# A change to a kernel

A Trainium2 kernel in Tile for eight cores. Each change is traced through the code before it is run; then its result is given, and at the end why.

## The inputs

From the reference program:

~~~python
D_MODEL = 2048
BATCH = 1
SEQ = 256
DEPTH = 2
N_MIXERS = 2
GRID_W = 64
NORM_EPS = 1e-6
MLSTM_HEADS = 4
MLSTM_V_DIM = D_MODEL // MLSTM_HEADS
MLSTM_QK_DIM = MLSTM_V_DIM // 2
MLSTM_CHUNK = 128
MLSTM_F_BIAS_LO = 3.0
MLSTM_F_BIAS_HI = 6.0
MLSTM_IN = 2 * MLSTM_HEADS * MLSTM_QK_DIM + 2 * MLSTM_HEADS * MLSTM_V_DIM + 4 * MLSTM_HEADS
ATTN_HEAD_DIM = 128
ATTN_Q_HEADS = D_MODEL // ATTN_HEAD_DIM
ATTN_KV_HEADS = 4
ATTN_GROUPS = ATTN_Q_HEADS // ATTN_KV_HEADS
ATTN_Q_BLOCK = 128
ROPE_THETA = 10000.0
ATTN_IN = (ATTN_Q_HEADS + 2 * ATTN_KV_HEADS) * ATTN_HEAD_DIM
PEER_HEADS = 8
PEER_N_KEYS = 128
PEER_EXPERTS = PEER_N_KEYS ** 2
PEER_TOPK = 16
PEER_QUERY_DIM = 256
PEER_HALF = PEER_QUERY_DIM // 2
PEER_TOKEN_BLOCK = 128
PEER_V_SCALE = PEER_HEADS ** -0.5
kernel_name = "hybrid_mlstm_axialgqa_peer_encoder"
_drawn_inputs = setup_float32
def setup_float32(seed: int = 0) -> dict:
    key = jax.random.key(0)
    ks = jax.random.split(key, 17)
    n_a = (DEPTH + N_MIXERS - 1) // N_MIXERS
    n_b = DEPTH // N_MIXERS
    f32 = jnp.float32
    nrm = lambda k, shape, scale: jax.random.normal(k, shape, f32) * scale
    gain = lambda k, shape: 1.0 + 0.05 * jax.random.normal(k, shape, f32)
    nq = ATTN_Q_HEADS * ATTN_HEAD_DIM
    f_bias = jnp.linspace(MLSTM_F_BIAS_LO, MLSTM_F_BIAS_HI, MLSTM_HEADS, dtype=f32)
    base = jnp.array([0.0, 1.0, 0.0, 1.0], f32)[:, None] * f_bias[None, :]
    return {
        'x': nrm(ks[0], (BATCH, SEQ, D_MODEL), 1.0),
        'ln_mix': gain(ks[1], (DEPTH, D_MODEL)),
        'ln_ffn': gain(ks[2], (DEPTH, D_MODEL)),
        'mlstm_w_in': nrm(ks[3], (n_a, D_MODEL, MLSTM_IN), D_MODEL ** -0.5),
        'mlstm_gate_bias': base[None] + nrm(ks[4], (n_a, 4, MLSTM_HEADS), 0.1),
        'mlstm_head_norm': gain(ks[5], (n_a, MLSTM_HEADS, MLSTM_V_DIM)),
        'mlstm_w_out': nrm(ks[6], (n_a, MLSTM_HEADS * MLSTM_V_DIM, D_MODEL), (MLSTM_HEADS * MLSTM_V_DIM) ** -0.5),
        'attn_w_in': nrm(ks[7], (n_b, D_MODEL, ATTN_IN), D_MODEL ** -0.5),
        'attn_q_norm': gain(ks[8], (n_b, ATTN_HEAD_DIM)),
        'attn_k_norm': gain(ks[9], (n_b, ATTN_HEAD_DIM)),
        'attn_w_out': nrm(ks[10], (n_b, nq, D_MODEL), nq ** -0.5),
        'peer_wq': nrm(ks[11], (DEPTH, D_MODEL, PEER_HEADS * PEER_QUERY_DIM), D_MODEL ** -0.5),
        'peer_k1': nrm(ks[12], (DEPTH, PEER_N_KEYS, PEER_HALF), PEER_HALF ** -0.5),
        'peer_k2': nrm(ks[13], (DEPTH, PEER_N_KEYS, PEER_HALF), PEER_HALF ** -0.5),
        'peer_u': nrm(ks[14], (DEPTH, PEER_EXPERTS, D_MODEL), D_MODEL ** -0.5),
        'peer_v': nrm(ks[15], (DEPTH, PEER_EXPERTS, D_MODEL), PEER_V_SCALE),
    }
def setup_float32(seed=0):
    import zlib
    import numpy as np
    out = dict(_drawn_inputs(seed))
    spreads = {}
    factors = {'attn_q_norm': 4.857, 'attn_k_norm': 4.643}
    for name, (base, spread) in spreads.items():
        noise = np.random.default_rng([zlib.crc32(name.encode()), seed]).standard_normal(out[name].shape)
        drawn = base * np.exp(spread * noise) if base else spread * noise
        out[name] = __import__('jax').numpy.asarray(drawn.astype(out[name].dtype))
    for name, factor in factors.items():
        out[name] = (out[name] * factor).astype(out[name].dtype)
    return out
def setup_inputs():
    return {k: jnp.asarray(v).astype(jnp.bfloat16) for k, v in setup_float32(0).items()}
~~~

## The kernel

This version passes the check below. Parts that the changes do not touch are left out, as marked.

~~~python
import numpy as np
import concourse.bass as bass
import concourse.tile as tile
from concourse import mybir
from concourse.masks import make_identity
AF = mybir.ActivationFunctionType
ALU = mybir.AluOpType
AX = mybir.AxisListType
BF = mybir.dt.bfloat16
F32 = mybir.dt.float32
F16 = mybir.dt.float16
I32 = mybir.dt.int32
ALLG = [list(range(8))]
EPS = 1e-6
ENG = {mybir.EngineType.PE, mybir.EngineType.Activation, mybir.EngineType.DVE, mybir.EngineType.Pool, mybir.EngineType.SP}
SH8 = ("core_a", "core_b", "hbm")
GROUPS = [(0, 1, 16, 0), (1, 1, 8, 16), (2, 1, 5, 24), (3, 1, 4, 29), (4, 1, 3, 33), (5, 3, 2, 36), (8, 8, 1, 42)]
NC = 50
NSLOT = 12
def input_shard_spec():
    return {
        "mlstm_head_norm": (None, ("core_a", "core_b"), "hbm"),
        "peer_wq": (None, None, SH8),
        "peer_u": (None, SH8, None),
        "peer_v": (None, SH8, None),
    }
def kernel(tc, ins, outs):
    nc = tc.nc
    K(tc, nc, ins, outs[0]).run()
class Carve:
    def __init__(self, pool, tag, bufs, kb=4):
        self.pool, self.tag, self.bufs, self.size = pool, tag, bufs, kb * 1024
        self.left, self.cur = 0, None
    def tile(self, shape, dt, **kw):
        size = 2 if dt in (BF, F16) else 4
        n = 1
        for d in shape[1:]:
            n *= d
        nb = (n * size + 31) // 32 * 32
        if nb > self.left:
            self.cur = self.pool.tile([128, self.size // 2], BF, tag=self.tag, bufs=self.bufs, name="carve")
            self.left = self.size
        o = (self.size - self.left) // 2
        self.left -= nb
        v = self.cur[0:shape[0], o:o + n * size // 2]
        if dt != BF:
            v = v.bitcast(dt)
        if len(shape) > 2:
            names = ["a", "b", "c", "d"][:len(shape) - 1]
            v = v.rearrange("p (%s) -> p %s" % (" ".join(names), " ".join(names)),
                            **{m: d for m, d in zip(names[1:], shape[2:])})
        return v
class K:
    def __init__(self, tc, nc, ins, out):
        self.tc, self.nc, self.ins, self.out = tc, nc, ins, out
        self.fq = []
        self.ugate = self.uhold = None
    def run(self):
        tc = self.tc
        with (
            tc.sbuf_pool(name="cst", bufs=1) as self.cst,
            tc.sbuf_pool(name="wk", bufs=1) as self.wk,
            tc.sbuf_pool(name="slab", bufs=1) as self.slab,
            tc.psum_pool(name="ps", bufs=1) as self.pp,
            tc.manual_schedule(engines=ENG),
        ):
            self.body()
    def mm(self):
        return self.pp.tile([128, 512], F32, tag="mm", bufs=4, name="mm")
    def gp(self):
        return self.pp.tile([128, 512], F32, tag="g", bufs=2, name="gps")
    def trp(self, shape, dt=F32):
        return self.pp.tile(shape, dt, tag="tr", bufs=2, name="tr")
    def slot(self, shape, dt=BF, name="slot"):
        return self.slab.tile(shape, dt, tag="slot", bufs=NSLOT, name=name)
    def sm(self, n, name, bufs=2):
        return self.wk.tile([128, n], F32, tag=name, bufs=bufs, name=name)
    def bcast(self, dst, src, pattern):
        tc = self.tc
        with tc.collective(replica_groups=ALLG, shared_outs=[dst], sems=1) as cc:
            (recv,) = cc.sems
            kw = dict(repeat=pattern) if pattern[0] == "R" and "(S" not in pattern else dict(rearrange=pattern)
            inc = cc.remote_dma_broadcast_einops(dst, src, remote_sem=recv, **kw)
            cc.wait_inc(recv, inc, acquire=[dst])
    def ag(self, dst, src):
        self.bcast(dst.bitcast(I32), src.bitcast(I32), "R p f -> S p R f")
    def a2a(self, dst, src):
        self.bcast(dst, src, "R p (S f) -> S p R f")
    def rsqrt(self, out, ss, n, scale=None, mix=()):
        mix = list(mix)
        go = lambda: mix and mix.pop(0)()
        v = self.nc.vector
        cols = out.shape[-1]
        x = self.sm(4, "rq_x")[:, 0:cols]
        y = self.sm(4, "rq_y")[:, 0:cols]
        t = self.sm(4, "rq_t")[:, 0:cols]
        v.tensor_scalar(x, ss, -0.5 / n if scale is None else scale, -0.5 * EPS, op0=ALU.mult, op1=ALU.add)
        go()
        v.tensor_scalar(y.bitcast(I32), x.bitcast(I32), -0.5, 0x5F3759DF - 2 ** 22 - 2 ** 30, op0=ALU.mult, op1=ALU.add)
        go()
        for it in range(2):
            if cols == 1:
                v.scalar_tensor_tensor(t, in0=y, scalar=y, in1=x, op0=ALU.mult, op1=ALU.mult)
            else:
                v.tensor_tensor(t, y, y, op=ALU.mult)
                go()
                v.tensor_tensor(t, t, x, op=ALU.mult)
                go()
            v.scalar_tensor_tensor(out if it == 1 else y, in0=t, scalar=1.5, in1=y, op0=ALU.add, op1=ALU.mult)
    def split_hl(self, hi, lo, ps, g=None):
        nc = self.nc
        nc.scalar.activation(hi, ps, AF.Copy, scale=1.0 if g is None else g)
        nc.vector.scalar_tensor_tensor(lo, in0=ps, scalar=1.0 if g is None else g, in1=hi, op0=ALU.mult, op1=ALU.subtract)
    def busy(self, n):
        t = self.mm()
        for _ in range(n):
            self.nc.tensor.matmul(t[:], lhsT=self.idb[:], rhs=self.iorep[:, 0:32, :].rearrange("p a b -> p (a b)"), start=True, stop=True)
    def fill(self, n):
        for _ in range(n):
            if self.fq:
                self.fq.pop(0)()
    def consts(self):
        nc, cst, ins = self.nc, self.cst, self.ins
# ... lines 124 to 126 left out
        self.x = self.wk.tile([128, 2, 2048], BF, tag="ge", name="x")
# ... lines 128 to 130 left out
        gr = cst.tile([16, 128], BF, name="gr")
        nc.sync.dma_start(out=gr[0:16, :], in_=ins["ln_mix"][0].rearrange("(k p) -> k p", p=128))
        self.idb = cst.tile([128, 128], BF, name="idb")
        make_identity(nc, self.idb[:])
        self.idf = cst.tile([128, 128], F32, name="idf")
        make_identity(nc, self.idf[:])
        self.gr = gr
        self.gcol = cst.tile([128, 22], F32, name="gcol")
        self.warm = cst.tile([128, 1], F32, name="warm")
        self.eps = cst.tile([128, 1], F32, name="eps")
        nc.gpsimd.memset(self.eps[:], EPS)
        self.zrow = cst.tile([2, 256], F32, name="zrow")
        nc.gpsimd.memset(self.zrow[:], 0.0)
        self.nsel = cst.tile([2, 2, 128], F32, name="nsel")
        nc.gpsimd.memset(self.nsel[:], -1.0)
        nc.gpsimd.affine_select(self.nsel[:], self.nsel[:], pattern=[[1, 2], [0, 128]], base=0, channel_multiplier=-1,
                                compare_op=ALU.is_equal, fill=0.0)
        cv = self.cv_un = Carve(self.wk, "ev", 2, 5)
        self.trif = cv.tile([128, 256], F32, name="trif")
        nc.gpsimd.memset(self.trif[:], 1.0)
        nc.gpsimd.affine_select(self.trif[:], self.trif[:], pattern=[[1, 256]], base=0, channel_multiplier=-1,
                                compare_op=ALU.is_ge, fill=0.0)
        self.trib = cv.tile([128, 256], F32, name="trib")
        nc.gpsimd.memset(self.trib[:], 1.0)
        nc.gpsimd.affine_select(self.trib[:], self.trib[:], pattern=[[-1, 256]], base=128, channel_multiplier=1,
                                compare_op=ALU.is_ge, fill=0.0)
    def consts_pool(self):
        nc, cst = self.nc, self.cst
        self.iorep = cst.tile([128, 128, 16], BF, name="iorep")
        nc.gpsimd.iota(self.iorep[:], pattern=[[1, 128], [0, 16]], base=0, channel_multiplier=0,
                       allow_small_or_imprecise_dtypes=True)
        self.jrev = cst.tile([128, 128], I32, name="jrev")
        nc.gpsimd.iota(self.jrev[:], pattern=[[-1, 128]], base=127, channel_multiplier=0)
        self.crev = cst.tile([128, NC], I32, name="crev")
        nc.gpsimd.iota(self.crev[:], pattern=[[-1, NC]], base=63, channel_multiplier=0)
    def gain_loads(self):
        nc, ins = self.nc, self.ins
        self.gown = self.cst.tile([3, 256], BF, name="gown")
        for row, nm, L in ((0, "ln_ffn", 0), (1, "ln_mix", 1), (2, "ln_ffn", 1)):
            src = ins[nm][L].rearrange("(p r c) -> r p c", p=4, r=8)
            nc.sync.dma_start(out=self.gown[row:row + 1, :].rearrange("o (p c) -> o p c", p=4), in_=src[bass.ds(self.pid_s, 1)])
    def key_loads(self):
        self.kn = []
        for L in range(2):
            for h, nm in enumerate(("peer_k1", "peer_k2")):
                kn = self.wk.tile([128, 128], BF, name=f"kn{L}{h}")
                self.nc.sync.dma_start(out=kn[:], in_=self.ins[nm][L])
                self.kn.append(kn)
    def consts2(self):
# ... lines 180 to 184 left out
        self.aiota = cst.tile([128, 16, 32], BF, name="aiota")
# ... lines 186 to 188 left out
        for L in range(2):
            kt = cst.tile([128, 2, 128], BF, name=f"kT{L}")
# ... lines 191 to 195 left out
        self.idh = cst.tile([128, 128], F16, name="idh")
        nc.vector.tensor_copy(self.idh[:], self.idb[:])
    def load_wout(self, src, name, eng=None, pid=None, t=None, gate=None):
        if t is None:
            t = self.slot([128, 16, 256], name=name)
        v = src.rearrange("(k q) (p r c) -> q k p r c", q=128, p=4, r=8)
        for p in range(4):
            ld = (eng or self.nc.sync).dma_start(out=t[:, :, p * 64:(p + 1) * 64],
                                   in_=v[:, :, p, bass.ds(self.pid_s if pid is None else pid, 1), :].rearrange("q k o c -> q k (o c)"))
            if gate is not None and p == 0:
                self.after(ld, gate)
        return t
    def load_perm(self, t, src, eng=None, whole=False):
        v = src.rearrange("(p r d j) c -> p d r j c", p=4, r=8, j=2)
        for p in range(4):
            o = t[p * 32:(p + 1) * 32].rearrange("q (r j) c -> q r j c", j=2)
            if whole:
                (eng or self.nc.sync).dma_start(out=o, in_=v[p])
                continue
            for j in range(2):
                self.nc.sync.dma_start(out=o[:, :, j, :], in_=v[p][:, :, j, :])
    def load_wq(self, L, eng=None):
        t = self.slot([128, 16, 256], name="wq")
        self.load_perm(t, self.ins["peer_wq"][L], eng, whole=True)
        return t
    def u_load(self, L, i):
        un = self.slab.tile([128, 8, 512], BF, tag="un", bufs=2, name="un")
        gate, self.ugate = self.ugate, None
        v = self.ins["peer_u"][L, i * 256:(i + 1) * 256, :].rearrange("(g e) (p c) -> p e g c", e=32, p=4)
        for p in range(4):
            ld = self.nc.sync.dma_start(out=un[p * 32:(p + 1) * 32], in_=v[p])
            if gate is not None and p == 0:
                self.after(ld, gate)
        return un
    def u_start(self, L, n=8):
        self.ut = [None] * n
        uns = [None] * n
        def load(i):
            uns[i] = self.u_load(L, i)
        def piece(i, q):
            def f():
                if q == 0:
                    self.ut[i] = self.slot([128, 8, 256, 2], name="ut")
                for g in (2 * q, 2 * q + 1):
                    self.nc.vector.transpose(self.ut[i][:].rearrange("p r e j -> p r (e j)").bitcast(F32)[:, :, g * 32:g * 32 + 32],
                                             uns[i][:, g, :].bitcast(F32).rearrange("p (r d) -> p r d", r=8))
                if q == 3 and i + 2 < n:
                    if self.uhold is None:
                        load(i + 2)
                    else:
                        self.uhold.append(lambda: load(i + 2))
            return f
# ... lines 248 to 250 left out
    def u_lhs(self, ut, i, b):
        return ut[i // 2][:, b // 2, (i % 2) * 128:(i % 2) * 128 + 128, b % 2]
    def after(self, inst, dep):
        self.tc.add_manual_dep(
            inst.ins, dep.ins.name,
            mybir.DependencyInfo(mybir.DependencyClass.Sync, mybir.DependencyReason.DATA), reason="pacing")
    def load_v(self, L, i, gate=None):
        vt = self.slot([128, 2, 2048], name="vt")
        v = self.ins["peer_v"][L, i * 256:(i + 1) * 256, :].rearrange("(h p) d -> p h d", p=128)
        for h in range(2):
            ld = self.nc.sync.dma_start(out=vt[:, h, :], in_=v[:, h, :])
            if gate is not None:
                self.after(ld, gate)
        return vt
    def share(self, xc, grow, prev=None):
        nc, wk = self.nc, self.wk
        xs = xc
        n = 512 if prev is None else 256
        pay = wk.tile([128, 514], BF, tag="pay", bufs=2, name="pay")
        if prev is not None:
            xs = wk.tile([128, 256], F32, tag="xs", bufs=2, name="xs")
            nc.vector.tensor_scalar(xs[:], xc[:], prev, None, op0=ALU.mult)
        tp = [self.trp([128, 128]) for _ in range(2)]
        sq = wk.tile([128, 256], BF, tag="sq", bufs=2, name="sq")
        nc.scalar.activation(sq[:], xc[:], AF.Square, accum_out=pay[:, n:n + 2].bitcast(F32))
        xv = xs[:].rearrange("t (j c) -> t j c", j=2)
        for j in range(2):
            nc.tensor.transpose(tp[j][:], xv[:, j, :], self.idf[:])
        for j in range(2):
            g = self.gcol[:, grow + j:grow + j + 1]
            if prev is None:
                self.split_hl(pay[:, j * 128:(j + 1) * 128], pay[:, 256 + j * 128:256 + (j + 1) * 128], tp[j][:], g)
            elif j == 0:
                nc.vector.tensor_scalar(pay[:, 0:128].bitcast(F16), tp[0][:], g, None, op0=ALU.mult)
            else:
                nc.scalar.activation(pay[:, 128:256].bitcast(F16), tp[1][:], AF.Copy, scale=g)
        ev = wk.tile([128, 8, n + 2], BF, tag="ev", bufs=2, name="ev")
        self.ag(ev[:], pay[:, 0:n + 2])
        return ev
    def rms(self, ev, inv_prev=None):
        nc = self.nc
        n = ev.shape[-1] - 2
        ss = self.sm(1, "ss")
        self.gate = nc.vector.tensor_reduce(ss[:], ev[:, :, n:n + 2].bitcast(F32).rearrange("p r o -> p (r o)"), axis=AX.X, op=ALU.add)
        rstd = self.sm(1, "rstd", 4)
        self.rsqrt(rstd[:], ss[:], 2048.0)
        if inv_prev is None:
            return rstd, rstd
        rel = self.sm(1, "rel", 4)
        nc.vector.tensor_tensor(rel[:], inv_prev[:], rstd[:], op=ALU.mult)
        return rstd, rel
    def inverse(self, rstd):
        r = self.sm(1, "inv", 4)
        self.nc.vector.reciprocal(r[:], rstd[:])
        return r
    def peer(self, L, evs, wq, vt, early_loads, late_loads, hooks, after_tile, inv_prev=(None, None)):
        nc, wk = self.nc, self.wk
        hl = L == 0
        ut = self.ut
        xdt = BF if hl else F16
        xn = wk.tile([128, 16, 256], xdt, tag="xn", name="xn")
        nparts = 2 if hl else 1
        qTs, rels, rstds, scs = [], [], [], []
        cv = Carve(wk, "B", 3)
        part = lambda a, n, b: (evs[a][:, b // 2, n * 256 + (b % 2) * 128:n * 256 + (b % 2) * 128 + 128]
                                if hl else evs[a][:, b // 2, (b % 2) * 128:(b % 2) * 128 + 128].bitcast(F16))
        tk = [None, None]
        for a in range(2):
# ... lines 319 to 333 left out
            qT = [wk.tile([128, 256], xdt, tag=f"qT{n}", bufs=2, name="qT") for n in range(nparts)]
            if hl:
                self.split_hl(qT[0][:], qT[1][:], qp[:, 0:256])
            else:
                nc.scalar.copy(qT[0][:], qp[:, 0:256])
            sp = self.gp()
# ... lines 340 to 343 left out
            sc = cv.tile([128, 2, 128], F32)
            pc = cv.tile([128, 2, 128], F32)
# ... lines 346 to 348 left out
            rbb = wk.tile([128, 128], F32 if hl else F16, tag="rbb", bufs=2, name="rbb")
# ... lines 350 to 360 left out
        ge = wk.tile([128, 16, 256], BF, tag="ge", name="ge")
        gt = wk.tile([128, 16, 256], BF, tag="gt", name="gt")
        idT = wk.tile([128, 3, 256], BF, tag="idT", name="idT")
# ... lines 364 to 379 left out
        def step(g, n):
            for _ in range(n):
                if next(g, 1) == 1:
                    return
        def ids(a):
            tp = self.trp([128, 3, 128], BF)
            for c in range(3):
                nc.tensor.transpose(tp[:, c, :], ess[a][:, c].rearrange("p r k -> p (r k)"), self.idb[:])
            nc.vector.tensor_copy(idT[:, :, a * 128:(a + 1) * 128], tp[:])
        def prep(m):
            t0 = m * 16
            if m % 2 == 0:
                A = wk.tile([128, 16, 32], BF, tag="A", bufs=2, name="A")
                nc.vector.tensor_tensor(
                    A[:], self.aiota[:], idT[:, 0:1, t0:t0 + 32].broadcast_to([128, 16, 32]), op=ALU.is_equal)
                nc.gpsimd.tensor_tensor(A[:], A[:], idT[:, 2:3, t0:t0 + 32].broadcast_to([128, 16, 32]), op=ALU.mult)
                st["A", m // 2] = A
            B = st["B", m] = wk.tile([128, 128, 16], BF, tag="B", bufs=3, name="B")
            nc.vector.tensor_tensor(B[:], self.iorep[:], idT[:, 1:2, t0:t0 + 16].broadcast_to([128, 128, 16]), op=ALU.is_equal)
        def picks(m):
            t0 = m * 16
            if m % 2 == 0:
                st["g"] = self.gp()
            A, B, g = st["A", m // 2], st["B", m], st["g"]
            for t in range(16):
                o = (m % 2) * 16 + t
                nc.tensor.matmul(g[:, o * 16:o * 16 + 16], lhsT=B[:, :, t], rhs=A[:, :, o], start=True, stop=True)
            if m % 2 == 1:
                nc.scalar.copy(gt[:, :, t0 - 16:t0 + 16], g[:].rearrange("p (t i) -> p i t", i=16))
        def hmul(eng, ta, tb, i0, i1):
            eng.tensor_tensor(ge[:, i0:i1, ta:tb], gt[:, i0:i1, ta:tb], ge[:, i0:i1, ta:tb], op=ALU.mult)
        def spread(a):
            es = wk.tile([128, 3, 8, 16], BF, tag="es", bufs=2, name="es")
            nc.gpsimd.tensor_copy(es[:].rearrange("p c r k -> p r c k"), evi[a][:].rearrange("p r (c k) -> p r c k", k=16))
            ess.append(es)
        act = act_gen()
        for a in range(2):
            t16 = self.topk1(*tk[a])
            pk = self.topk2(t16)
            ev = evi[a] = wk.tile([128, 8, 48], BF, tag="evi", bufs=2, name="evi")
            self.ag(ev[:], pk[:])
            if a == 0:
                spread(0)
            self.fill(2)
            step(act, 64)
        step(act, 16)
        ids(0)
        prep(0)
        prep(1)
        self.fill(40)
        if hl:
            self.u_start(1)
        spread(1)
        step(act, 24)
        ids(1)
        for m in range(8):
            prep(m + 2)
            if m % 2 == 1 or m > 3:
                self.fill(1)
            picks(m)
            if m < 7:
                step(act, 9)
            if m == 5:
                hmul(nc.gpsimd, 0, 64, 0, 12)
        hmul(nc.vector, 64, 128, 0, 12)
        step(act, 256)
        hmul(nc.vector, 0, 128, 12, 16)
        hooks.get("after_act", lambda: None)()
        xo = []
        rcs = [None, None]
        def vgen(a, chunks, first):
            ops = [self.mm() for _ in range(4)]
            rcs[a] = []
            where = {n: (c, c.index(n)) for c in chunks for n in c}
            po = None
            for i, n in [(i, n) for i in range(first) for n in range(4)] + [(i, n) for n in range(4) for i in range(first, 16)]:
                nc.tensor.matmul(ops[n][:], lhsT=ge[:, i, a * 128:(a + 1) * 128],
                                 rhs=vt[i // 2][:, i % 2, n * 512:(n + 1) * 512], start=(i == 0), stop=(i == 15))
                if i == 15:
                    c, k = where[n]
                    kw = lambda t: dict(tag="B", bufs=3) if len(c) > 1 else dict(tag=t, bufs=2)
                    if k == 0:
                        po = wk.tile([128, 8, len(c), 64], BF, name="po", **kw("pT"))
                    e = nc.vector.tensor_copy if len(chunks) == 1 and n % 2 == 0 else nc.scalar.copy
                    cp = e(po[:, :, k, :], ops[n][:].rearrange("t (r c) -> t r c", r=8))
                    if a == 1:
                        self.ugate = cp
                    if k == len(c) - 1:
                        rc = wk.tile([128, 8, len(c) * 64], BF, name="rc", **kw("p"))
                        self.a2a(rc[:], po[:].rearrange("t r p c -> t (r p c)"))
                        rcs[a].append((rc, c[0], len(c)))
                yield
        def total(a):
            sp = self.gp()
            for k, (rc, p0, np_) in enumerate(rcs[a]):
                for r in range(8):
                    mm = nc.tensor.matmul(sp[:, p0 * 64:(p0 + np_) * 64], lhsT=self.idb[:], rhs=rc[:, r, :],
                                          start=(r == 0 and k == 0), stop=(r == 7), skip_group_check=True)
                    if r == 0 and k == 0:
                        self.gate = mm
            x = wk.tile([128, 256], F32, tag="xo", bufs=4, name="xo")
            nc.vector.tensor_tensor(x[:].rearrange("t (j p d) -> t p j d", j=2, p=4),
                                    sp[:, 0:256].rearrange("t (p d j) -> t p j d", p=4, j=2),
                                    self.xres[a][:].rearrange("t (j p d) -> t p j d", j=2, p=4), op=ALU.add)
            return x
        def vlast():
            todo = []
            for a in range(2):
                for n in range(4):
                    o = self.mm()
                    for i in range(16):
# ... lines 491 to 494 left out
                        if i == 15:
                            po = wk.tile([128, 512], BF, tag="pT", bufs=2, name="po")
                            nc.scalar.copy(po[:], o[:])
                            rc = wk.tile([128, 8, 64], BF, tag="p", bufs=2, name="rc")
# ... lines 499 to 501 left out
            todo.pop(0)()
        v0 = vgen(0, ((0, 1, 2, 3),), 16) if hl else vlast()
        for m in range(8, 16):
            if m + 2 < 16:
                prep(m + 2)
            self.fill(1)
            picks(m)
            step(v0, 7)
            if m == 11:
                hmul(nc.gpsimd, 128, 192, 0, 16)
        hmul(nc.vector, 192, 256, 0, 16)
        if not hl:
            step(v0, 1000)
            return
        hooks.get("after_h", lambda: None)()
        hooks.get("after_g", lambda: None)()
        self.fill(2)
        step(v0, 64)
        self.fill(3)
        v1 = vgen(1, ((0, 1, 2), (3,)), 8)
        step(v1, 14)
        xo.append(total(0))
        hooks.get("after_rc", lambda: None)()
        step(v1, 6)
        st0 = after_tile(0, xo[0])
        self.fill(4)
        self.uhold = []
        self.fill(1)
        hooks.get("in_v1", lambda x: None)(st0)
        step(v1, 64)
        for f in self.uhold:
            f()
        self.uhold = None
        w = hooks.get("wait1", lambda x: iter(()))(st0)
        next(w, 1)
        xo.append(total(1))
        st1 = after_tile(1, xo[1])
# ... lines 539 to 541 left out
    def topk1(self, sc, pc):
        nc = self.nc
        nc.vector.scalar_tensor_tensor(pc.bitcast(I32), in0=sc.bitcast(I32), scalar=-128,
                                       in1=self.jrev[:].unsqueeze(1).broadcast_to([128, 2, 128]),
                                       op0=ALU.bitwise_and, op1=ALU.bitwise_or)
        t16 = self.wk.tile([128, 2, 16], F32, tag="t16", bufs=2, name="t16")
        for h in range(2):
            nc.vector.max(t16[:, h, 0:8], pc[:, h, :])
            nc.vector.match_replace(sc[:, h, :], t16[:, h, 0:8], pc[:, h, :], -3e38)
            nc.vector.max(t16[:, h, 8:16], sc[:, h, :])
        return t16
    def topk2(self, t16):
        nc, wk = self.nc, self.wk
        pk = wk.tile([128, 48], BF, tag="pk", bufs=2, name="pk")
        li = wk.tile([128, 2, 16], I32, tag="li", name="li")
        nc.vector.tensor_scalar(li[:], t16[:].bitcast(I32), 127, None, op0=ALU.bitwise_and)
        lf = wk.tile([128, 2, 16], F32, tag="lf", name="lf")
        nc.vector.tensor_scalar(lf[:, 0, :], li[:, 0, :], -128.0, 127.0 * 128.0, op0=ALU.mult, op1=ALU.add)
        nc.vector.tensor_scalar(lf[:, 1, :], li[:, 1, :], -1.0, 127.0, op0=ALU.mult, op1=ALU.add)
        cand = wk.tile([128, NC], F32, tag="cand", name="cand")
        ec = wk.tile([128, NC], F32, tag="ec", name="ec")
        for (a0, na, nb, off) in GROUPS:
# ... lines 564 to 567 left out
            elif nb == 1:
                o = lambda t: t[:, off:off + na]
                i0 = lambda t: t[:, 0, a0:a0 + na]
                i1 = lambda t: t[:, 1, 0:1].broadcast_to([128, na])
            else:
                o = lambda t: t[:, off:off + na * nb].rearrange("p (x y) -> p x y", x=na)
                i0 = lambda t: t[:, 0, a0:a0 + na].unsqueeze(2).broadcast_to([128, na, nb])
# ... lines 575 to 577 left out
        cp = wk.tile([128, NC], F32, tag="cp", name="cp")
        nc.vector.scalar_tensor_tensor(cp[:].bitcast(I32), in0=cand[:].bitcast(I32), scalar=-64, in1=self.crev[:],
                                       op0=ALU.bitwise_and, op1=ALU.bitwise_or)
        top = wk.tile([128, 16], F32, tag="top", name="top")
        ef = wk.tile([128, 16], F32, tag="ef", name="ef")
        junk = wk.tile([128, 16, NC], F32, tag="B", bufs=3, name="junk")
        gs, ng = self.sm(1, "gs"), self.sm(1, "ng")
        gt = wk.tile([128, 16], F32, tag="gtop", name="gtop")
# ... lines 586 to 596 left out
        ei = wk.tile([128, 16], I32, tag="ei", name="ei")
        nc.vector.tensor_copy(ei[:], ef[:])
        e1 = wk.tile([128, 2, 16], I32, tag="e1", name="e1")
# ... lines 600 to 603 left out
    def mlstm(self):
        nc, wk, ins, cst = self.nc, self.wk, self.ins, self.cst
# ... lines 606 to 610 left out
        def win(pr, kh):
            t = self.slot([128, 4, 2, 512], name="win")
            t = t[:].rearrange("p a b c -> p (a b c)").rearrange("p (k j c) -> p k j c", k=8, j=2)
            for j in range(2):
                c = 128 if pr == 0 else 256
                nc.sync.dma_start(out=t[:, :, j, 0:c], in_=wseg[:, kh * 8:kh * 8 + 8, bass.ds(offs[pr * 2 + j], c)])
            wt[(pr, kh)] = t
        win(0, 0)
        wg = wk.tile([128, 16, 16], BF, tag="sq", bufs=2, name="wg")
        nc.sync.dma_start(out=wg[:], in_=w[:, 6144:6160].rearrange("(k p) c -> p k c", p=128))
        gb = cst.tile([128, 16], BF, name="gb")
# ... lines 622 to 626 left out
        hn = wk.tile([128, 256], BF, tag="hn", name="hn")
# ... lines 628 to 631 left out
        xh = wk.tile([128, 16, 256], BF, tag="gt", name="xh")
        xl = wk.tile([128, 16, 256], BF, tag="xn", name="xl")
        ss = wk.tile([128, 2], F32, tag="ss0", name="ss0")
        for a in range(2):
            sq = wk.tile([128, 2048], BF, tag="B", bufs=3, name="sqx")
            nc.scalar.activation(sq[:], x[:, a, :], AF.Square, accum_out=ss[:, a:a + 1])
        tps = []
        for q in range(4):
            tp = self.pp.tile([128, 4, 2, 128], BF, tag="mm", bufs=4, name="xtp")
# ... lines 641 to 653 left out
        rstd = wk.tile([128, 2], F32, tag="rstd0", name="rstd0")
# ... lines 655 to 663 left out
        def qk(ks):
            for k in ks:
                for j in range(2):
                    for n, xx in enumerate((xh, xl)):
                        nc.tensor.matmul(pq[:, j * 256:(j + 1) * 256], lhsT=wt[(0, k // 8)][:, k % 8, j, 0:128], rhs=xx[:, k, :],
                                         start=(k == 0 and j == 0 and n == 0), stop=(k == 15 and n == 1), skip_group_check=True)
        po = [self.mm() for _ in range(2)]
        def vo_gen():
            for a in range(2):
                for k in range(16):
                    for n, xx in enumerate((xh, xl)):
                        nc.tensor.matmul(po[a][:], lhsT=xx[:, k, a * 128:(a + 1) * 128],
                                         rhs=wt[(1, k // 8)][:, k % 8].rearrange("p j c -> p (j c)"),
                                         start=(k == 0 and n == 0), stop=(k == 15 and n == 1))
                        yield
        vo_it = vo_gen()
        def vo(n):
            for _ in range(n):
                next(vo_it, None)
        qk(range(0, 12))
        gall = wk.tile([128, 2, 4, 4], F32, tag="gall", name="gall")
        for a in range(2):
            nc.vector.scalar_tensor_tensor(gall[:, a].rearrange("p g h -> p (g h)"), in0=gp[:, a, :], scalar=rstd[:, a:a + 1],
                                           in1=gb[:], op0=ALU.mult, op1=ALU.add)
        gsel = wk.tile([128, 2, 4], F32, tag="gsel", name="gsel")
        nc.vector.tensor_copy(gsel[:], gall[:, :, :, bass.ds(self.pid_v // 2, 1)].rearrange("p a g o -> p a (g o)"))
        gv = gsel[:].rearrange("p a (d c) -> p a d c", c=2)
        self.fill(2)
        fab = wk.tile([128, 2, 2], F32, tag="fab", name="fab")
        nc.scalar.activation(fab[:], gv[:, :, :, 1], AF.Abs)
        nc.scalar.activation(fab[:], fab[:], AF.Exp, scale=-1.0)
        nc.scalar.activation(fab[:], fab[:], AF.Ln, bias=1.0)
        lfc = wk.tile([128, 2, 2], F32, tag="lfc", name="lfc")
        nc.vector.scalar_tensor_tensor(lfc[:], in0=gv[:, :, :, 1], scalar=0.0, in1=fab[:], op0=ALU.min, op1=ALU.subtract)
        self.fill(2)
        trf, one, trb = trif[:, 0:128], trif[:, 128:256], trib[:, 128:256]
        bp = self.trp([128, 2, 2])
        nc.tensor.matmul(bp[:, 0, 0:1], lhsT=trf, rhs=lfc[:, 0, 0:1], start=True, stop=True)
        nc.tensor.matmul(bp[:, 1, 0:1], lhsT=one, rhs=lfc[:, 0, 0:1], start=True, stop=False)
        nc.tensor.matmul(bp[:, 1, 0:1], lhsT=trf, rhs=lfc[:, 1, 0:1], start=False, stop=True)
        nc.tensor.matmul(bp[:, 0, 1:2], lhsT=trb, rhs=lfc[:, 0, 1:2], start=True, stop=False)
        nc.tensor.matmul(bp[:, 0, 1:2], lhsT=one, rhs=lfc[:, 1, 1:2], start=False, stop=True)
        nc.tensor.matmul(bp[:, 1, 1:2], lhsT=trb, rhs=lfc[:, 1, 1:2], start=True, stop=True)
        bcol = wk.tile([128, 2, 2], F32, tag="bcol", name="bcol")
        nc.vector.tensor_copy(bcol[:], bp[:])
        acol = wk.tile([128, 2, 2], F32, tag="acol", name="acol")
        nc.vector.tensor_tensor(acol[:], gv[:, :, :, 0], bcol[:], op=ALU.subtract)
        qk(range(12, 16))
        cvb = Carve(self.wk, "B", 3)
        qT, kT = cvb.tile([128, 256], F32), cvb.tile([128, 256], F32)
        nc.scalar.copy(qT, pq[:, 0:256])
        nc.scalar.copy(kT, pq[:, 256:512])
        self.fill(1)
        ar = self.trp([2, 256])
        for a in range(2):
            nc.tensor.transpose(ar[0:2, a * 128:(a + 1) * 128], acol[:, a, :], self.idf[:])
        mrow = wk.tile([2, 2, 256], F32, tag="mrow", name="mrow")
        nc.vector.tensor_tensor_scan(mrow[:, 0, :], ar[:], self.zrow[:], 0.0, op0=ALU.max, op1=ALU.max)
        nc.vector.tensor_tensor_scan(mrow[:, 1, ::-1], ar[:, ::-1], self.zrow[:], 0.0, op0=ALU.max, op1=ALU.max)
        rb = self.gp()
        for a in range(2):
            nc.tensor.matmul(rb[:, a * 128:(a + 1) * 128], lhsT=rstd[:, a:a + 1].broadcast_to([128, 128]),
                             rhs=self.idf[:], start=True, stop=True)
        vo(4)
        sev = []
        for s in range(2):
            sp = self.mm()
            nc.tensor.matmul(sp[:, 0:256], lhsT=kT[:, s * 128:(s + 1) * 128], rhs=qT, start=True, stop=True)
            pay = wk.tile([128, 514], BF, tag="pay", bufs=2, name="pay")
            nc.scalar.copy(pay[:, 0:512].bitcast(F32), sp[:, 0:256])
            ev = wk.tile([128, 8, 512], BF, name="sev", **(dict(tag="ev", bufs=2) if s == 0 else dict(tag="ge")))
            self.ag(ev[:], pay[:, 0:512])
            sev.append(ev)
            vo(2)
        self.fill(1)
        mb = self.gp()
        for d in range(2):
            nc.tensor.matmul(mb[:, d * 256:(d + 1) * 256], lhsT=self.nsel[:, d, :], rhs=mrow[:, d, :], start=True, stop=True)
        mc = self.trp([128, 2, 2])
        for a in range(2):
            for d in range(2):
                nc.tensor.matmul(mc[:, a, d:d + 1], lhsT=mrow[:, d, a * 128:(a + 1) * 128], rhs=self.nsel[:, d, 0:1], start=True, stop=True)
        flo = wk.tile([128, 2, 2], F32, tag="flo", name="flo")
        rs16 = wk.tile([128, 2], F32, tag="rs16", name="rs16")
        nc.vector.tensor_scalar(rs16[:], rstd[:], 1.0 / 16.0, None, op0=ALU.mult)
        W = {}
        for d in range(2):
            for s in range(2):
                lo, n = ((s * 128, 256 - s * 128) if d == 0 else (0, (s + 1) * 128))
                e = cv.tile([128, n], F32)
                nc.vector.tensor_scalar(e, mb[:, d * 256 + lo:d * 256 + lo + n], acol[:, s, d:d + 1], 0.0, op0=ALU.add, op1=ALU.min)
                nc.scalar.activation(e, e, AF.Exp)
                W[(d, s)] = (e, lo, n)
        nc.vector.tensor_tensor(flo[:], mc[:], bcol[:], op=ALU.subtract)
        nc.scalar.activation(flo[:], flo[:], AF.Exp)
        for d in range(2):
            for s in range(2):
                e, lo, n = W[(d, s)]
                mk = trif[:, 0:n] if d == 0 else trib[:, 256 - n:256]
                nc.gpsimd.tensor_tensor(e, e, mk, op=ALU.mult)
                nc.vector.tensor_tensor(e, e, rb[:, lo:lo + n], op=ALU.mult)
        vo(24)
        self.consts_pool()
        self.fill(2)
        self.gain_loads()
        self.key_loads()
        cv = cvb
        vv = cv.tile([128, 2, 257], F32)
        nc.gpsimd.memset(vv[:, :, 256:257], 1.0)
        so = cv.tile([128, 2, 256], F32)
        h = cv.tile([128, 2, 256], F32)
        h5 = wk.tile([128, 256], F32, tag="h5", name="h5")
        nc.gpsimd.tensor_scalar(h5[:], hn[:], 0.5, None, op0=ALU.mult)
        rhalf = wk.tile([128, 2], F32, tag="rhalf", name="rhalf")
        nc.vector.tensor_scalar(rhalf[:], rstd[:], 0.5, None, op0=ALU.mult)
        ss2 = cv.tile([128, 2, 256], F32)
        for s in range(2):
            pair = sev[s][:, bass.ds(self.pid_v // 2 * 2, 2), :].bitcast(F32)
            nc.vector.tensor_tensor(ss2[:, s, :], pair[:, 0, :], pair[:, 1, :], op=ALU.add)
            for d in range(2):
                e, lo, n = W[(d, s)]
                nc.vector.scalar_tensor_tensor(e, in0=ss2[:, s, lo:lo + n], scalar=rs16[:, s:s + 1], in1=e, op0=ALU.mult, op1=ALU.mult)
        for a in range(2):
            nc.vector.tensor_scalar(vv[:, a, 0:256], po[a][:, 0:256], rstd[:, a:a + 1], None, op0=ALU.mult)
            nc.scalar.activation(so[:, a, :], po[a][:, 256:512], AF.Tanh, scale=rhalf[:, a:a + 1])
            if a == 0:
                vo(64)
                self.fill(5)
                self.wo0 = self.load_wout(ins["mlstm_w_out"][0], "wo0", nc.scalar, self.pid_a)
                self.xres = []
                xc0 = cst.tile([128, 2, 256], BF, name="xc0")
                xcv = ins["x"][0].rearrange("(a t) (p r c) -> t a p r c", t=128, p=4, r=8)
                for b in range(2):
                    nc.scalar.dma_start(out=xc0[:, b, :].rearrange("t (p c) -> t p c", p=4),
                                        in_=xcv[:, b, :, bass.ds(self.pid_a, 1), :].rearrange("t p o c -> t p (o c)"))
                    self.xres.append(xc0[:, b, :].rearrange("t (p d j) -> t j p d", p=4, j=2))
                self.wq0 = self.load_wq(0)
        evs = []
        for a in range(2):
            nps = []
            dn = wk.tile([128, 2], F32, tag="dn", bufs=2, name="dn")
            for d in range(2):
                np_ = self.mm()
                ss_ = [0] if (d == 0 and a == 0) else ([1] if (d == 1 and a == 1) else [0, 1])
                for ii, s in enumerate(ss_):
                    e, lo, n = W[(d, s)]
# ... lines 810 to 821 left out
            pay = wk.tile([128, 514], BF, tag="pay", bufs=2, name="pay")
# ... lines 823 to 827 left out
            sq = wk.tile([128, 256], BF, tag="sq", bufs=2, name="sq")
            nc.scalar.activation(sq[:], h[:, a, :], AF.Square, accum_out=pay[:, 512:514].bitcast(F32))
            ev = wk.tile([128, 8, 514], BF, tag="ev", bufs=2, name="ev")
# ... lines 831 to 834 left out
    def mlstm_out(self, a, ev, wo, xc):
        nc, wk = self.nc, self.wk
        ops = [self.mm() for _ in range(2)]
        for hh in range(4):
            for n in range(2):
                for k in range(4):
                    kk = hh * 4 + k
                    nc.tensor.matmul(ops[hh // 2][:, (hh % 2) * 256:(hh % 2) * 256 + 256],
                                     lhsT=ev[:, kk // 2, n * 256 + (kk % 2) * 128:n * 256 + (kk % 2) * 128 + 128], rhs=wo[:, kk, :].rearrange("q (p d j) -> q j p d", p=4, j=2),
                                     start=(n == 0 and k == 0 and hh % 2 == 0), stop=(n == 1 and k == 3), skip_group_check=True)
        rh = self.sm(4, "rh")
        sv = ev[:, :, 512:514].bitcast(F32).rearrange("p (h two) o -> p h (two o)", two=2)
        nc.vector.tensor_tensor(rh[:], sv[:, :, 0], sv[:, :, 1], op=ALU.add)
        self.rsqrt(rh[:], rh[:], 512.0)
        self.fill(2 if a == 0 else 1)
        xo = wk.tile([128, 256], F32, tag="xo", bufs=4, name="xo")
        for hh in range(4):
            v4 = lambda t: t.rearrange("t (j p d) -> t j p d", j=2, p=4)
            nc.vector.scalar_tensor_tensor(v4(xo[:]), in0=v4(ops[hh // 2][:, (hh % 2) * 256:(hh % 2) * 256 + 256]),
                                           scalar=rh[:, hh:hh + 1], in1=xc if hh == 0 else v4(xo[:]), op0=ALU.mult, op1=ALU.add)
        return xo
    def rope_consts(self):
        nc, ins, wk = self.nc, self.ins, self.wk
        n_freq = 32
        t = np.arange(256)
        fr = (10000.0 ** (-np.arange(n_freq, dtype=np.float32) / n_freq)).astype(np.float32)
# ... lines 861 to 863 left out
        rp = wk.tile([128, 2048], F32, tag="xn", name="rope")
# ... lines 865 to 871 left out
    def rope_tables(self):
        nc, tb = self.nc, self.ropetb
        cs_t, gq = self.rope_in
        for a in range(2):
            for hd in range(3):
                g = gq[:, 0 if hd < 2 else 1, :].rearrange("p (f two) -> p f two", two=2)
                for w, (par, c) in enumerate(((0, 0), (1, 1), (0, 1), (1, 0))):
                    nc.gpsimd.tensor_tensor(tb[:, a, hd, w, :], g[:, :, par], cs_t[:, a, c, :], op=ALU.mult)
    def load_attn_q(self):
        tq = self.wk.tile([128, 16, 256], BF, tag="gt", name="awq")
        self.load_perm(tq, self.ins["attn_w_in"][0][:, bass.ds(self.pid_s * 256, 256)])
        return tq
    def load_attn_k(self):
        kvh = self.pid_s // 2
        tk = self.slot([128, 16, 2, 128], name="awk")
        for sg in range(2):
            self.load_perm(tk[:, :, sg, :], self.ins["attn_w_in"][0][:, bass.ds(kvh * 128 + 2048 + sg * 512, 128)])
        return tk
    def attn_mm(self, pj, ev, aw, b0, b1):
        nc = self.nc
        for b in range(b0, b1):
            lh = ev[:, b // 2, (b % 2) * 128:(b % 2) * 128 + 128].bitcast(F16)
            nc.tensor.matmul(pj[:, 0:256], lhsT=lh, rhs=aw[0][:, b, :], start=(b == 0), stop=(b == 15), skip_group_check=True)
            nc.tensor.matmul(pj[:, 256:512], lhsT=lh, rhs=aw[1][:, b].rearrange("p s c -> p (s c)"), start=False, stop=(b == 15),
                             skip_group_check=True)
    def attn_norm(self, a, pj, rel):
        nc, wk, at, tb = self.nc, self.wk, self.at, self.ropetb
# ... lines 899 to 901 left out
        for hd in range(3):
            sq = wk.tile([128, 256], BF, tag="sq", bufs=2, name="sq")
# ... lines 904 to 923 left out
    def attn_begin(self):
        cv = Carve(self.wk, "B", 3)
        self.at = dict(qk=cv.tile([128, 3, 128], F32), tA=[cv.tile([128, 3, 64], F32) for _ in range(2)],
                       tB=[cv.tile([128, 3, 64], F32) for _ in range(2)], qr=cv.tile([128, 3, 128], F16),
                       vv=cv.tile([128, 2, 128], BF), qT=cv.tile([128, 3, 256], F16))
    def attn_tiles(self):
# ... lines 930 to 939 left out
        for a in range(2):
            nm, sm = self.sm(2, "nm"), self.sm(2, "smx")
            nc.vector.tensor_reduce(nm[:], sps[a], axis=AX.X, op=ALU.max, negate=True)
            p = wk.tile([128, 2, 256], BF, tag="p", bufs=2, name="p")
# ... lines 944 to 946 left out
        for a in range(2):
            p, sm = pss[a]
            pay = wk.tile([128, 514], BF, tag="pay", bufs=2, name="pay")
# ... lines 950 to 952 left out
            pT = wk.tile([128, 2, 2, 128], BF, tag="pT", bufs=2, name="pT")
# ... lines 954 to 962 left out
            eo = wk.tile([128, 8, 256], BF, tag="ev", bufs=2, name="ev")
# ... lines 964 to 966 left out
    def attn_out(self, eo, wo, xc):
        nc, wk = self.nc, self.wk
        op = self.mm()
        for k in range(16):
            nc.tensor.matmul(op[:, 0:256], lhsT=eo[:, k // 2, (k % 2) * 128:(k % 2) * 128 + 128],
                             rhs=wo[:, k, :].rearrange("q (p d j) -> q j p d", p=4, j=2),
                             start=(k == 0), stop=(k == 15))
        xo = wk.tile([128, 256], F32, tag="xo", bufs=4, name="xo")
        nc.vector.tensor_tensor(xo[:], op[:, 0:256], xc[:], op=ALU.add)
        return xo
    def body(self):
        nc, wk, ins = self.nc, self.wk, self.ins
        self.consts()
        evh = self.mlstm()
        vt0 = []
        ev1 = []
        for a in range(2):
            xo = self.mlstm_out(a, evh[a], self.wo0, self.xres[a])
            self.xres[a] = xo
            ev1.append(self.share(xo, 16))
        self.fill(3)
        early = [lambda i=i: vt0.append(self.load_v(0, i, self.gate)) for i in range(2)]
        late = []
        box = {}
        def vload(lst, L, i, gate=False):
            return lambda: lst.append(self.load_v(L, i, self.pkgate if gate else None))
        def set_(k, f):
            def g():
                box[k] = f()
            return g
        late = {0: [vload(vt0, 0, 2)], 1: [vload(vt0, 0, 3, True)], 2: [vload(vt0, 0, 4, True)], 4: [vload(vt0, 0, 5)],
                5: [vload(vt0, 0, 6), vload(vt0, 0, 7)]}
        keep = {}
        def in_v1(ev):
            keep["r"] = self.rms(ev, self.cur_inv[0])
        def wait1(ev):
            self.attn_begin()
            pj = keep["pj"] = self.mm()
            self.attn_mm(pj, ev, (box["awq"], box["awk"]), 0, 8)
            self.fill(2)
            yield
            self.attn_mm(pj, ev, (box["awq"], box["awk"]), 8, 16)
# ... lines 1009 to 1023 left out
        inv2 = [self.inverse(r) for r in r2]
        self.fill(3)
        ev3 = []
        for a in range(2):
            x3 = self.attn_out(eo[a], wo1, self.xres[a])
            self.xres[a] = x3
            ev3.append(self.share(x3, 20, r2[a][:, 0:1]))
            self.fill(1)
        vt1 = []
        early = [lambda: vt1.append(self.load_v(1, 0, self.gate))]
# ... lines 1034 to 1036 left out
        def final(a, n, rc):
            sp = self.gp()
            for r in range(8):
                nc.tensor.matmul(sp[:, 0:64], lhsT=self.idb[:], rhs=rc[:, r, :], start=(r == 0), stop=(r == 7))
            xb = wk.tile([128, 64], BF, tag="sq", bufs=2, name="xb")
            nc.vector.tensor_tensor(xb[:].rearrange("t (d j) -> t j d", j=2), sp[:, 0:64].rearrange("t (d j) -> t j d", j=2),
                                    self.xres[a][:].rearrange("t (j p d) -> t p j d", j=2, p=4)[:, n], op=ALU.add)
            f = wk.tile([128, 8, 64], BF, tag="ev", bufs=2, name="fin")
            self.ag(f[:], xb[:])
            nc.sync.dma_start(out=self.out[0, a * 128:(a + 1) * 128, n * 512:(n + 1) * 512], in_=f[:].rearrange("t r c -> t (r c)"))
        self.peer(1, ev3, wq1, vt1, early, late, {}, final, inv_prev=inv2)
~~~

## The check

Each version is built for the chip and then run in the instruction-level simulator with its race detector on. The run must end, and the outputs must be finite and agree with the reference within bounds. A version can fail by a data race, a semaphore race, a deadlock, NaN or inf, wrong values, a read of memory that it has not written, or a refusal by the build. The simulator fills memory that was never written with NaN and refuses most reads of bytes that still belong to an earlier tile. Tile gives a tile its slot at its first write; tiles of one tag take their slots in the order in which the code first writes them, while other ready work may be reordered; a deadlock over slots is found when the kernel is built.

## Change 1, to the kernel above

~~~diff
--- before.py
+++ after.py
@@ -420,7 +420,7 @@
             self.ag(ev[:], pk[:])
             if a == 0:
                 spread(0)
-            self.fill(2)
+            self.fill(1)
             step(act, 64)
         step(act, 16)
         ids(0)
@@ -434,7 +434,7 @@
         ids(1)
         for m in range(8):
             prep(m + 2)
-            if m % 2 == 1 or m > 3:
+            if m > 0:
                 self.fill(1)
             picks(m)
             if m < 7:
@@ -515,16 +515,16 @@
             return
         hooks.get("after_h", lambda: None)()
         hooks.get("after_g", lambda: None)()
-        self.fill(2)
+        self.fill(1)
         step(v0, 64)
-        self.fill(3)
+        self.fill(6)
         v1 = vgen(1, ((0, 1, 2), (3,)), 8)
         step(v1, 14)
         xo.append(total(0))
         hooks.get("after_rc", lambda: None)()
         step(v1, 6)
         st0 = after_tile(0, xo[0])
-        self.fill(4)
+        self.fill(5)
         self.uhold = []
         self.fill(1)
         hooks.get("in_v1", lambda x: None)(st0)
@@ -688,14 +688,14 @@
         gsel = wk.tile([128, 2, 4], F32, tag="gsel", name="gsel")
         nc.vector.tensor_copy(gsel[:], gall[:, :, :, bass.ds(self.pid_v // 2, 1)].rearrange("p a g o -> p a (g o)"))
         gv = gsel[:].rearrange("p a (d c) -> p a d c", c=2)
-        self.fill(2)
+        self.fill(4)
         fab = wk.tile([128, 2, 2], F32, tag="fab", name="fab")
         nc.scalar.activation(fab[:], gv[:, :, :, 1], AF.Abs)
         nc.scalar.activation(fab[:], fab[:], AF.Exp, scale=-1.0)
         nc.scalar.activation(fab[:], fab[:], AF.Ln, bias=1.0)
         lfc = wk.tile([128, 2, 2], F32, tag="lfc", name="lfc")
         nc.vector.scalar_tensor_tensor(lfc[:], in0=gv[:, :, :, 1], scalar=0.0, in1=fab[:], op0=ALU.min, op1=ALU.subtract)
-        self.fill(2)
+        self.fill(4)
         trf, one, trb = trif[:, 0:128], trif[:, 128:256], trib[:, 128:256]
         bp = self.trp([128, 2, 2])
         nc.tensor.matmul(bp[:, 0, 0:1], lhsT=trf, rhs=lfc[:, 0, 0:1], start=True, stop=True)
@@ -713,7 +713,7 @@
         qT, kT = cvb.tile([128, 256], F32), cvb.tile([128, 256], F32)
         nc.scalar.copy(qT, pq[:, 0:256])
         nc.scalar.copy(kT, pq[:, 256:512])
-        self.fill(1)
+        self.fill(0)
         ar = self.trp([2, 256])
         for a in range(2):
             nc.tensor.transpose(ar[0:2, a * 128:(a + 1) * 128], acol[:, a, :], self.idf[:])
@@ -735,7 +735,7 @@
             self.ag(ev[:], pay[:, 0:512])
             sev.append(ev)
             vo(2)
-        self.fill(1)
+        self.fill(3)
         mb = self.gp()
         for d in range(2):
             nc.tensor.matmul(mb[:, d * 256:(d + 1) * 256], lhsT=self.nsel[:, d, :], rhs=mrow[:, d, :], start=True, stop=True)
@@ -764,7 +764,7 @@
                 nc.vector.tensor_tensor(e, e, rb[:, lo:lo + n], op=ALU.mult)
         vo(24)
         self.consts_pool()
-        self.fill(2)
+        self.fill(4)
         self.gain_loads()
         self.key_loads()
         cv = cvb
@@ -788,7 +788,7 @@
             nc.scalar.activation(so[:, a, :], po[a][:, 256:512], AF.Tanh, scale=rhalf[:, a:a + 1])
             if a == 0:
                 vo(64)
-                self.fill(5)
+                self.fill(8)
                 self.wo0 = self.load_wout(ins["mlstm_w_out"][0], "wo0", nc.scalar, self.pid_a)
                 self.xres = []
                 xc0 = cst.tile([128, 2, 256], BF, name="xc0")
@@ -846,7 +846,7 @@
         sv = ev[:, :, 512:514].bitcast(F32).rearrange("p (h two) o -> p h (two o)", two=2)
         nc.vector.tensor_tensor(rh[:], sv[:, :, 0], sv[:, :, 1], op=ALU.add)
         self.rsqrt(rh[:], rh[:], 512.0)
-        self.fill(2 if a == 0 else 1)
+        self.fill(3)
         xo = wk.tile([128, 256], F32, tag="xo", bufs=4, name="xo")
         for hh in range(4):
             v4 = lambda t: t.rearrange("t (j p d) -> t j p d", j=2, p=4)
@@ -984,7 +984,7 @@
             xo = self.mlstm_out(a, evh[a], self.wo0, self.xres[a])
             self.xres[a] = xo
             ev1.append(self.share(xo, 16))
-        self.fill(3)
+        self.fill(4)
         early = [lambda i=i: vt0.append(self.load_v(0, i, self.gate)) for i in range(2)]
         late = []
         box = {}
~~~

### Trace

1. The diff, hunk by hunk. Every hunk alters only a `self.fill(n)` count, so each moves closures popped from `self.fq`.
   - top-k loop in `peer`: 2 to 1 per tile.
   - m loop 0..7: the condition becomes `m > 0`.
   - before `step(v0, 64)`: 2 to 1. After it: 3 to 6.
   - after `after_tile(0, ...)`: 4 to 5.
   - `mlstm`: 2→4, 2→4, 1→0, 1→3, 2→4, 5→8.
   - `mlstm_out`: 2/1 → 3/3.
   - `body`: 3→4.
   - Touched: tags `slot` (12 buffers) and `un` (2 buffers), the DVE and sync queues, `ugate`, `uhold`. No shape, index, PSUM tag or operand changes.

2. The queue. `u_start` has `n=8` and pieces q = 0..3, which gives 32 closures. The lines that enqueue them are partly left out; the order i-major, q-minor is taken from the q == 0 and q == 3 tests. Piece 4i makes `ut[i]`; piece 4i+3 issues `load(i + 2)`.

3. Layer 0 counts. Before: 2+2+1+1+2+5 = 13 at `wo0`, then 3, then 3, giving 19 at `peer`. After: 4+4+0+3+4+8 = 23 at `wo0`, 29 after `mlstm_out`, and the `fill(4)` empties the queue at 32. `fill` has `if self.fq`, so a surplus pop is harmless.

4. Does the earlier `ut` starve a slot? Old order: four `win`, `ut0..3`, `wo0`, `wq0`. New order: four `win`, `ut0..5`, `wo0`, `wq0`, exactly 12 tiles. Piece 24 (`ut6`) is tile 13, in `mlstm_out(0)`. It needs a `win` tile back. `qk(range(12, 16))` and `vo(64)` lie before it: `vo_gen` yields 2*16*2 = 64 times, and 4+2+2+24+64 covers all. All four `win` readers precede `ut6`. They feed `ut6`, `ut7`, `vt0[0]`, `vt0[1]`.

5. The next tiles, `vt0[2..7]`, are issued by the late keys 0, 1, 2, 4, 5, 5. Even under strict rotation they meet `ut0`, `ut1`, `ut2`, `ut3`, `ut4`, `ut5`. Keys look like act blocks, though `act_gen` is partly left out. `wo0` and `wq0` are also dead by then. The total before layer 1 is still 22 tiles.

6. `un`: could a load overwrite data still being transposed? The closure issues `load(i + 2)` only after the four pieces of i have been emitted, and Tile makes the write wait for them. That closes it at any fill count. The `ut` list seen by `act` is complete before `act` starts, so no lhs is unwritten.

7. Does a DVE transpose between `fab` and `lfc`, or before `bp`, disturb operands? `transpose` takes `un` and writes its own `ut`; PSUM is untouched. Cross-engine waits are generated per tile. `fill(0)` merely issues nothing. In `mlstm_out` the `rh` operands stay in their own tiles.

8. Layer 1, queued by `u_start(1)` after `fill(40)`. Old: m = 1,3,4,5,6,7 gives 6, m = 8..15 gives 8, `fill(2)` makes 16. New: 7 + 8 + 1 = 16. Before `step(v0, 64)` both stand at pieces 0..15, hence `ut0..ut3`. With eight `vt0` tiles that is exactly 12 slots. One more there would be fatal: DVE would wait on a `vt0` release behind its own `po` copies.

9. After `v0`: old `fill(3)` does pieces 16..18 (`ut4`); new `fill(6)` does 16..21 (`ut4`, `ut5`), both before v1. Which releases serve them? In `vgen(1, ..., 8)` the first 32 steps are i-major with four n each. `vt0[0]` is finished at step 8, `vt0[1]` at 16, `vt0[2]` at 24.

10. Can that close a cycle? DVE stalls at `ut5` until step 16. PE runs 14 steps, then `total(0)`, then 6 steps. The 14 steps need `mm` banks evacuated by `v0` copies, emitted before the fill. The matmuls of `total(0)` need `rc`, sent from `po`, whose copies are also earlier. The DVE add in `total` is behind the stall, but PE does not wait for it before steps 15..20. The first PE wait on it is in `share`, after step 20. So step 16 is reached and `ut5` proceeds.

11. A margin remains. If a slot tile such as `awk` is first written in `after_h` or `after_g`, it takes `vt0[0]`. Then `ut5` needs `vt0[2]` at step 24, beyond the `share` transposes, and DVE and PE would block each other. The hook table is in the omitted part of `body`, so this stays open. A tile placed in `after_rc` comes behind `ut5` and does no harm.

12. `fill(5)`: pieces 22..26. `ut6` at piece 24 waits for `vt0[3]` (step 32), or a later `vt0` if the hooks took slots. That fill follows the `share` transposes, and v1's copies use `nc.scalar.copy` since `len(chunks)` is 2. `step(v1, 64)` therefore runs without DVE, closing the suspicion.

13. `uhold`: old piece 23 came after `self.uhold = []`, so `load(7)` was deferred and gated on `ugate`. New piece 23 falls in `fill(5)`, so `load(7)` goes out at once, with `ugate` None. Is the gate a data need? `after` gives `reason="pacing"`; the `un` wait stands alone. `uhold` stays empty because piece 27 has i+2 = 8. `for f in self.uhold` does nothing. The stale `ugate` meets no further `u_load`.

14. `wait1`: `fill(2)` reaches piece 28 (`ut7`), when v1 has released all `vt0`. Eight `ut` plus `awk`, `wo1`, `wq1` and `vt1[0]` make 12. Later fills find fewer or no pieces. Layer 1's `fill(1)` also tolerates an empty list.

15. Weighing. Data hazards and unwritten reads close by the generated waits and by list completeness. The riskiest new access is the write of layer 1's `ut5` ahead of v1, closed by the `vt0[1]` release in `step(v1, 6)` before `share`. The count of 16 before `v0` is preserved. The only live fault is a slot deadlock if a hook takes a slot before that fill. The forecast is a pass, with deadlock as the alternative.

Verdict before the run: it passes the check (chance of passing: 69 in 100).

### Result

The version passed the check.

## Why change 1 passed

A near version deadlocked:

~~~text
concourse.bass_interp.DeadlockException: Deadlock detected!
Tile mm_2073 (needed by I-2077, InstMatmult from kernel.py::456) is waiting for a slot of tag 'mm' (without tag= or offset=, a tile's tag is its name) of pool 'ps' (bufs=4); all of that tag's slots are held by mm_1774, mm_1776, mm_2071, mm_2072.
Tile ut_2032 (needed by I-2033, InstStreamTranspose from kernel.py::240) is waiting for a slot of tag 'slot' of pool 'slab' (bufs=12); all of that tag's slots are held by ut_1487, ut_1627, ut_1787, ut_1912, vt_1081, vt_1084, vt_1209, vt_1246, vt_1342, vt_1437, vt_1547, vt_1550.
[cut]
~~~

From that version to this one:

~~~diff
--- before.py
+++ after.py
@@ -516,7 +516,7 @@
         hooks.get("after_h", lambda: None)()
         hooks.get("after_g", lambda: None)()
-        self.fill(4)
+        self.fill(1)
         step(v0, 64)
-        self.fill(4)
+        self.fill(6)
         v1 = vgen(1, ((0, 1, 2), (3,)), 8)
         step(v1, 14)
@@ -525,5 +525,5 @@
         step(v1, 6)
         st0 = after_tile(0, xo[0])
-        self.fill(4)
+        self.fill(5)
         self.uhold = []
         self.fill(1)
~~~

It could most easily break before the last copies of `v0`. After `u_start(1)` this version pops 7 (`m > 0`), 8 (m = 8..15) and 1, so 16 pieces precede `step(v0, 64)`. They make four `ut`; with eight `vt` that is exactly 12 slots. The line that holds it is `self.fill(1)` before `step(v0, 64)`.

The near version has `self.fill(4)` there, and 7+8+4 = 19 reaches piece 16, a fifth `ut`. The message shows it: `ut_2032` waits behind four `ut` and eight `vt`. `mm_2073` waits behind `mm_1774`, `mm_1776`, `mm_2071`, `mm_2072`. The first two are likely v0's n = 0 and n = 2 outputs, which `nc.vector.tensor_copy` evacuates when `n % 2 == 0`. Those copies come in steps 61..64 of `v0`, and 8*7 = 56 are done, so they sit on the Vector queue behind the transpose. The transpose needs a `vt` released by `v1`, `v1` needs those banks: a cycle.

With `fill(6)` after `step(v0, 64)` the copies are already issued. `ut4` then waits for v1 step 8 and `ut5` for step 16, both within 14+6 = 20.

The deciding rule, from the message and the written order that `tc.manual_schedule(engines=ENG)` keeps on every engine: in such a region, a slot wait must not stand on an engine's queue ahead of work on that same queue that its release needs.

On a chip. No chip run of this version is shown, and a pass in the simulator leaves that open.

The trace in hindsight. The forecast was right. Step 8 decided it, counting 16 pieces and stating that one more "would be fatal", exactly the near version's cycle; step 10 cleared the new place after `v0`.
Step 1 is false in "Every hunk alters only a `self.fill(n)` count": the m loop changes its `if`, from `m % 2 == 1 or m > 3` to `m > 0`, which the same step lists.
Step 7 misplaces a fill: the first stands before `fab` and the second after `lfc`, so none lies between them.
Step 12 names the wrong release for the case without hook tiles: after `ut4` and `ut5` take `vt0[0]` and `vt0[1]`, `ut6` takes `vt0[2]`, at v1 step 24; it needs `vt0[3]`, at step 32, only if a hook's tile comes first. The conclusion stands, since `step(v1, 64)` reaches both.
Step 11's doubt about `after_h` and `after_g` is settled by the pass.
Steps 2 and 5 rested on left-out lines (enqueue order, late keys), and step 14 partly on the omitted part of `body`.

To carry over. When a change moves queued transposes across a generator's last steps, count the slots taken by then, and check that no transpose waiting for a slot stands on the Vector queue ahead of the PSUM copies that the slot's release needs.
